# A change to a kernel

A Trainium2 kernel in Tile. Each change is traced through the code before it is run; then its result is given, and at the end why.

## The inputs

From the reference program:

~~~python
D_MODEL = 1024
BATCH = 1
SEQ = 512
DEPTH = 1
PLE_DIM = 256
MOBA_HEADS = 8
MOBA_HEAD_DIM = D_MODEL // 16
MOBA_WIDTH = MOBA_HEADS * MOBA_HEAD_DIM
MOBA_BLOCK = 256
MOBA_TOPK = 3
MOBA_Q_CHUNK = 64
RET_HEADS = 4
RET_HEAD_DIM = D_MODEL // 8
RET_WIDTH = RET_HEADS * RET_HEAD_DIM
RET_CHUNK = 256
MIX_WIDTH = MOBA_WIDTH + RET_WIDTH
IN_PROJ_WIDTH = 3 * MOBA_WIDTH + 4 * RET_WIDTH
SEQ_PAD_MULTIPLE = 256
D_FF = 2816
CONV_WIDTH = 3
RMS_EPS = 1e-6
GN_EPS = 1e-5
kernel_name = "hymba_moba_retnet_convffn_ple"
_drawn_inputs = setup_inputs
def setup_inputs(seed: int = 0) -> dict:
    key = jax.random.key(seed)
    ks = jax.random.split(key, 17)
    f32 = jnp.float32
    def nrm(k, shape, scale):
        return jax.random.normal(k, shape, f32) * scale
    def gain(k, shape):
        return 1.0 + 0.02 * jax.random.normal(k, shape, f32)
    return {
        "x": nrm(ks[0], (BATCH, SEQ, D_MODEL), 1.0),
        "p": nrm(ks[1], (DEPTH, BATCH, SEQ, PLE_DIM), 1.0),
        "attn_norm": gain(ks[2], (DEPTH, D_MODEL)),
        "w_in": nrm(ks[3], (DEPTH, D_MODEL, IN_PROJ_WIDTH), D_MODEL ** -0.5),
        "ret_norm": gain(ks[4], (DEPTH, RET_WIDTH)),
        "w_out": nrm(ks[5], (DEPTH, MIX_WIDTH, D_MODEL), MIX_WIDTH ** -0.5),
        "ffn_norm": gain(ks[6], (DEPTH, D_MODEL)),
        "w_up": nrm(ks[7], (DEPTH, D_MODEL, D_FF), D_MODEL ** -0.5),
        "w_gate": nrm(ks[8], (DEPTH, D_MODEL, D_FF), D_MODEL ** -0.5),
        "conv_w": nrm(ks[9], (DEPTH, CONV_WIDTH, D_FF), CONV_WIDTH ** -0.5),
        "conv_b": nrm(ks[10], (DEPTH, D_FF), 0.01),
        "w_down": nrm(ks[11], (DEPTH, D_FF, D_MODEL), D_FF ** -0.5),
        "ple_norm": gain(ks[12], (DEPTH, D_MODEL)),
        "w_ple": nrm(ks[13], (DEPTH, PLE_DIM, D_MODEL), PLE_DIM ** -0.5),
        "w_ple_gate": nrm(ks[14], (DEPTH, D_MODEL, D_MODEL), D_MODEL ** -0.5),
        "final_norm": gain(ks[15], (D_MODEL,)),
    }
def setup_inputs(seed=0):
    import zlib
    import numpy as np
    out = dict(_drawn_inputs(seed))
    spreads = {}
    factors = {'attn_norm': 3.098,
     'ret_norm': 7.192,
     'ffn_norm': 10.718,
     'conv_b': 31.787,
     'ple_norm': 200.0,
     'final_norm': 23.374,
     'p': 6.569,
     'w_ple': 6.536,
     'w_ple_gate': 8.0}
    for name, (base, spread) in spreads.items():
        noise = np.random.default_rng([zlib.crc32(name.encode()), seed]).standard_normal(out[name].shape)
        drawn = base * np.exp(spread * noise) if base else spread * noise
        out[name] = __import__('jax').numpy.asarray(drawn.astype(out[name].dtype))
    for name, factor in factors.items():
        out[name] = (out[name] * factor).astype(out[name].dtype)
    return out
~~~

## The kernel

This version passes the check below.

~~~python
from contextlib import ExitStack
import numpy as np
import concourse.bass as bass
import concourse.tile as tile
from concourse import mybir
from concourse.masks import make_identity
from concourse._compat import with_exitstack
F32 = mybir.dt.float32
F32R = mybir.dt.float32r
I32 = mybir.dt.int32
AF = mybir.ActivationFunctionType
ALU = mybir.AluOpType
AX = mybir.AxisListType
P = 128
T = 512
D = 1024
NT = T // P
ND = D // P
HM = 8
DH = 64
MW = HM * DH
HR = 4
DR = 128
RW = HR * DR
F = 2816
NF = F // P
PLE = 256
RMS_EPS = 1e-6
GN_EPS = 1e-5
NEG = -3.0e38
HEAP = 76
V_FFN, V_PLE, V_RET, V_CW, V_CB, V_ROWS = 0, 8, 16, 20, 86, 108
@with_exitstack
def hybrid_layer_kernel(ctx, tc, x, p, attn_norm, w_in, ret_norm, w_out, ffn_norm, w_up, w_gate,
                        conv_w, conv_b, w_down, ple_norm, w_ple, w_ple_gate, final_norm, decay, out):
    nc = tc.nc
    x, p, w_in, w_out, w_up, w_gate, w_down, w_ple, w_ple_gate = (
        x[0], p[0, 0], w_in[0], w_out[0], w_up[0], w_gate[0], w_down[0], w_ple[0], w_ple_gate[0])
    out = out[0]
    const = ctx.enter_context(tc.tile_pool(name="const", bufs=1))
    heap = ctx.enter_context(tc.tile_pool(name="heap", bufs=HEAP))
    wpool = ctx.enter_context(tc.tile_pool(name="wpool", bufs=1))
    small = ctx.enter_context(tc.tile_pool(name="small", bufs=4))
    psum = ctx.enter_context(tc.tile_pool(name="psum", bufs=8, space=bass.MemoryType.PSUM))
    n_of = {}
    def nm(s):
        n_of[s] = n_of.get(s, 0) + 1
        return f"{s}_{n_of[s]}"
    def h2k(s, dt=F32):
        return heap.tile([P, T], dt, tag="b2k", name=nm(s))
    def ps(s):
        return psum.tile([P, T], F32, tag="ps", name=nm(s))
    def sm(s, n=4, dt=F32):
        return small.tile([P, n], dt, tag=f"sm{n}", name=nm(s), bufs=12)
    def f(a):
        return a.bitcast(F32)
    def hi_of(src, s, scale=None):
        hi = h2k(s + "h", F32R)
        nc.scalar.activation(hi, src, AF.Copy, scale=1.0 if scale is None else scale)
        return hi
    def split(src, s):
        hi = hi_of(src, s)
        lo = h2k(s + "l", F32R)
        nc.vector.tensor_tensor(lo, src, f(hi), op=ALU.subtract)
        return hi, lo
    def split_scaled(src, g, s):
        hi = hi_of(src, s, scale=g)
        lo = h2k(s + "l", F32R)
        nc.vector.scalar_tensor_tensor(lo, src, g, f(hi), op0=ALU.mult, op1=ALU.subtract)
        return hi, lo
    def mm3(acc, a, b, first, last):
        nc.tensor.matmul(acc, a[0], b[0], start=first, stop=False)
        nc.tensor.matmul(acc, a[0], b[1], start=False, stop=False)
        nc.tensor.matmul(acc, a[1], b[0], start=False, stop=last)
    jobs, parts, ready, pindex = [], [], {}, {}
    def add_job(load, shape, keys, heaped=False):
        jobs.append([load, shape, None])
        for i, key in enumerate(keys):
            pindex[key] = len(parts)
            parts.append((key, len(jobs) - 1, i, heaped))
    def w_cols(keys, src, k0, nk, c0s, per=P):
        def load(raw):
            if all(b - a == per for a, b in zip(c0s, c0s[1:])):
                runs = [(0, len(c0s))]
            else:
                runs = [(j, 1) for j in range(len(c0s))]
            for j, n in runs:
                nc.sync.dma_start(raw[:, :, j * per:(j + n) * per],
                                  src[k0 * P:(k0 + nk) * P, c0s[j]:c0s[j] + n * per].rearrange("(k p) c -> p k c", p=P))
        add_job(load, (nk, len(c0s) * per, per), keys)
    def w_rows(keys, src, k0, c0, heaped=False):
        def load(raw):
            nc.sync.dma_start(raw, src[k0 * P:(k0 + 4) * P, c0:c0 + T].rearrange("(k p) c -> p k c", p=P))
        add_job(load, (4, T, 0), keys, heaped)
    issued, halved = [0], [0]
    def fetch(upto):
        while issued[0] < min(upto, len(jobs)):
            load, (nk, cols, _), _ = job = jobs[issued[0]]
            raw = wpool.tile([P, 2048], F32, tag="wr", name=nm("wr"), bufs=2)[:, :nk * cols]
            raw = raw.rearrange("p (k c) -> p k c", k=nk)
            load(raw)
            job[2] = raw
            issued[0] += 1
    def last_of(engine):
        return next(i for i in reversed(nc.cur_bb.bb.instructions) if i.engine == engine)
    def prepare(upto):
        while halved[0] < min(upto, len(parts)):
            key, j, i, heaped = parts[halved[0]]
            final = halved[0] + 1 == len(parts) or parts[halved[0] + 1][1] != j
            fetch(j + 2 if final else j + 1)
            (nk, cols, per), raw = jobs[j][1:]
            if heaped:
                ready[key] = split(raw[:, i, :], "wg")
            else:
                part = raw[:, :, i * per:(i + 1) * per] if per else raw[:, 2 * i:2 * i + 2, :]
                n, c = part.shape[1:]
                hi, lo = (wpool.tile([P, 1024], F32R, tag=tag, name=nm(tag), bufs=4)[:, :n * c].rearrange(
                    "p (k c) -> p k c", k=n) for tag in ("wh", "wl"))
                nc.scalar.activation(hi, part, AF.Copy)
                aside = key[0] in ("mv", "rq", "rk", "rg", "mq", "mk", "out") and key not in (("mv", 0), ("mv", 1))
                (nc.gpsimd if aside else nc.vector).tensor_tensor(lo, part, f(hi), op=ALU.subtract)
                ready[key] = (hi, lo)
            halved[0] += 1
    def need(key, ahead=1):
        prepare(pindex[key] + 1 + ahead)
        return ready.pop(key)
    QK = {"mq": 0, "mk": MW, "mv": 2 * MW, "rq": 3 * MW, "rk": 3 * MW + RW, "rv": 3 * MW + 2 * RW,
          "rg": 3 * MW + 3 * RW}
    for k in range(2):
        w_rows([("mv", 2 * k), ("mv", 2 * k + 1)], w_in, 4 * k, QK["mv"])
    feature_tiles = [(n, h) for h in range(HR) for n in ("rq", "rk", "rg")]
    feature_tiles += [(n, h) for h in range(HR) for n in ("mk", "mq")]
    for i in range(0, len(feature_tiles), 2):
        two = feature_tiles[i:i + 2]
        w_cols(two, w_in, 0, ND, [QK[n] + P * h for n, h in two])
        if i >= 16:
            w_cols([("out", 1, i // 2 - 8)], w_out, 4, 4, [256 * (i // 2 - 8)], 256)
    w_cols([("out", 1, 2), ("out", 1, 3)], w_out, 4, 4, [512, 768], 256)
    for g in range(2):
        w_cols([("out", 0, 2 * g), ("out", 0, 2 * g + 1)], w_out, 0, 4, [512 * g, 512 * g + 256], 256)
    HALVES = ((0, 12), (12, 10))
    for h, (f0, nf) in enumerate(HALVES):
        for ft in range(f0, f0 + nf, 2):
            w_cols([("up", ft), ("up", ft + 1)], w_up, 0, ND, [ft * P, (ft + 1) * P])
            w_cols([("gate", ft), ("gate", ft + 1)], w_gate, 0, ND, [ft * P, (ft + 1) * P])
        for g in range(4):
            for kc in range(2):
                if h == 1 and g >= 2 and kc == 1:
                    w_rows([("pg", 0, 4 * (g - 2) + j) for j in range(4)], w_ple_gate, 4 * (g - 2), 0, True)
                w_cols([("down", h, kc, 2 * g), ("down", h, kc, 2 * g + 1)], w_down, f0 + kc * nf // 2, nf // 2,
                       [256 * g, 256 * g + P])
    for k in range(2):
        w_rows([("pg", 1, 4 * k + j) for j in range(4)], w_ple_gate, 4 * k, T, True)
    ident = const.tile([P, P], F32, name="ident")
    make_identity(nc, ident)
    xn, vraw = [], []
    grow = const.tile([ND, P], F32, name="grow")
    nc.gpsimd.dma_start(grow, attn_norm[0].rearrange("(r c) -> r c", c=P))
    for k in range(ND):
        t = h2k("xn")
        nc.sync.dma_start(t.rearrange("p (t c) -> p t c", t=NT),
                          x[:, k * P:(k + 1) * P].rearrange("(t p) c -> p t c", p=P))
        xn.append(t)
        t = h2k("vraw")
        nc.sync.dma_start(t, w_in[k * P:(k + 1) * P, QK["rv"]:QK["rv"] + RW])
        vraw.append(t)
    ones = const.tile([P, 1], F32, name="ones")
    nc.vector.memset(ones, 1.0)
    blank = h2k("blank", F32R)
    nc.vector.memset(f(blank), 0.0)
    warm = ps("warm")
    for i in range(6):
        nc.tensor.matmul(warm, blank[:, :P], blank, start=True, stop=True)
    nc.scalar.activation(blank[:, :P], f(blank[:, :P]), AF.Copy)
    vrow = const.tile([V_ROWS, P], F32, name="vrow")
    for r, a in ((V_FFN, ffn_norm), (V_PLE, ple_norm), (V_RET, ret_norm)):
        v = a[0].rearrange("(r c) -> r c", c=P)
        nc.sync.dma_start(vrow[r:r + v.shape[0], :], v)
    nc.sync.dma_start(vrow[V_CW:V_CB, :], conv_w[0].rearrange("j (r c) -> (j r) c", c=P))
    nc.sync.dma_start(vrow[V_CB:V_ROWS, :], conv_b[0].rearrange("(r c) -> r c", c=P))
    fetch(2)
    gv_ps = ps("gv")
    nc.tensor.transpose(gv_ps[:, :ND], grow, ident[:ND, :ND])
    gv = const.tile([P, ND], F32, name="gv")
    nc.vector.tensor_copy(gv, gv_ps[:, :ND])
    def rsqrt(total, n, scale, eps, s):
        v = sm(s + "v", n)
        nc.vector.tensor_scalar(v, total, scale, eps, op0=ALU.mult, op1=ALU.add)
        return rsqrt_of(v, n, s)
    def rsqrt_of(v, n, s):
        sh = sm(s + "s", n, I32)
        nc.vector.tensor_scalar(sh, v.bitcast(I32), 1, None, op0=ALU.logical_shift_right)
        half = sm(s + "f", n)
        nc.vector.tensor_scalar(half, v, -0.5, None, op0=ALU.mult)
        y0 = sm(s + "y", n, I32)
        nc.vector.tensor_scalar(y0, sh, -1.0, float(0x5F3759DF), op0=ALU.mult, op1=ALU.add)
        y = y0.bitcast(F32)
        for i in range(3):
            t = sm(s + "t", n)
            if n == 1:
                nc.vector.scalar_tensor_tensor(t, y, half, y, op0=ALU.mult, op1=ALU.mult)
            else:
                nc.vector.tensor_tensor(t, y, y, op=ALU.mult)
                nc.vector.tensor_tensor(t, t, half, op=ALU.mult)
            y2 = sm(s + "y", n)
            nc.vector.scalar_tensor_tensor(y2, t, 1.5, y, op0=ALU.add, op1=ALU.mult)
            y = y2
        return y
    def row_of(y, s):
        r = ps(s)
        for t in range(NT):
            nc.tensor.transpose(r[:, t * P:(t + 1) * P], y[:, t:t + 1].to_broadcast([P, P]), ident)
        return r
    def column_sums(sq, s):
        r = ps(s)
        for t in range(NT):
            nc.tensor.matmul(r[:, t:t + 1], sq[:, t * P:(t + 1) * P], ones, start=True, stop=True)
        return r[:, :NT]
    xT, h1 = [], []
    ss = const.tile([P, ND, NT], F32, name="ss")
    def enter(k):
        tp = ps("xt")
        for t in range(NT):
            nc.tensor.transpose(tp[:, t * P:(t + 1) * P], xn[k][:, t * P:(t + 1) * P], ident)
        wh = hi_of(vraw[k], "rvw")
        g = gv[:, k:k + 1]
        hi = hi_of(tp, "h1", scale=g)
        r = h2k("xT")
        nc.scalar.activation(r, tp, AF.Copy)
        xT.append(r)
        wl, lo = h2k("rvwl", F32R), h2k("h1l", F32R)
        nc.vector.tensor_tensor(wl, vraw[k], f(wh), op=ALU.subtract)
        nc.vector.scalar_tensor_tensor(lo, tp, g, f(hi), op0=ALU.mult, op1=ALU.subtract)
        h1.append((hi, lo))
        return wh, wl
    def sum_squares(k):
        sq = h2k("sq")
        nc.gpsimd.tensor_tensor(sq, xn[k], xn[k], op=ALU.mult)
        nc.vector.tensor_reduce(ss[:, k, :], sq.rearrange("p (t c) -> p t c", t=NT), axis=AX.X, op=ALU.add)
    def token_tile(k, t):
        return h1[k][0][:, t * P:(t + 1) * P], h1[k][1][:, t * P:(t + 1) * P]
    rv_acc = [ps("rv") for _ in range(NT)]
    w_next = enter(0)
    for k in range(ND):
        w = w_next
        if k + 1 < ND:
            w_next = enter(k + 1)
        if k + 2 == ND:
            with tc.issue_after(last_of(mybir.EngineType.Activation)), tc.issue_after(last_of(mybir.EngineType.DVE)):
                prepare(2)
        for t in range(NT):
            mm3(rv_acc[t], token_tile(k, t), w, k == 0, k == ND - 1)
        sum_squares(k)
    tot = sm("tot")
    nc.vector.tensor_reduce(tot, ss.rearrange("p k t -> p t k"), axis=AX.X, op=ALU.add)
    r1 = const.tile([P, NT], F32, name="r1")
    nc.vector.tensor_copy(r1, rsqrt(tot, NT, 1.0 / D, RMS_EPS, "r1"))
    vec_ps = ps("vec")
    nc.tensor.transpose(vec_ps[:, :V_ROWS], vrow, ident[:V_ROWS, :V_ROWS])
    vec = const.tile([P, V_ROWS], F32, name="vec")
    nc.scalar.activation(vec, vec_ps[:, :V_ROWS], AF.Copy)
    def g_of(row):
        return vec[:, row:row + 1]
    base = h2k("base")
    nc.gpsimd.iota(base, pattern=[[1, T]], base=-384, channel_multiplier=-1, allow_small_or_imprecise_dtypes=True)
    nc.gpsimd.affine_select(base, base, pattern=[[-1, T]], base=384, channel_multiplier=1,
                            compare_op=ALU.is_ge, fill=NEG)
    mv_acc = []
    rv, mv = [], []
    for kk in range(4):
        w = need(("mv", kk))
        for t in range(NT):
            if kk == 0:
                mv_acc.append(ps("mv"))
            for k in (2 * kk, 2 * kk + 1):
                mm3(mv_acc[t], token_tile(k, t), (w[0][:, k % 2, :], w[1][:, k % 2, :]), k == 0, k == ND - 1)
        a = h2k("va")
        nc.scalar.activation(a, rv_acc[kk], AF.Copy, scale=r1[:, kk:kk + 1])
        mean = sm("vm")
        nc.vector.tensor_reduce(mean, a.rearrange("p (h e) -> p h e", h=HR), axis=AX.X, op=ALU.add)
        nc.vector.tensor_scalar(mean, mean, 1.0 / DR, None, op0=ALU.mult)
        c = h2k("vc")
        for h in range(HR):
            nc.vector.tensor_scalar(c[:, h * DR:(h + 1) * DR], a[:, h * DR:(h + 1) * DR], mean[:, h:h + 1], None,
                                    op0=ALU.subtract)
        rv.append(split(c, "rv"))
        if kk == 2:
            r1p = row_of(r1, "r1p")
            r1b = h2k("r1b")
            nc.scalar.activation(r1b, r1p, AF.Copy)
    mix = [None] * ND
    HALF = (slice(0, DH), slice(DH, 2 * DH))
    qs, sil = {}, {}
    def project(name, i):
        w = need((name, i))
        acc = ps("pj")
        for k in range(ND):
            mm3(acc, (w[0][:, k, :], w[1][:, k, :]), h1[k], k == 0, k == ND - 1)
        t = h2k("pt")
        nc.vector.scalar_tensor_tensor(t, acc, DH ** -0.5 if name == "mq" else 1.0, r1b, op0=ALU.mult, op1=ALU.mult)
        if name == "rg":
            sil[i] = h2k("sil")
            nc.scalar.activation(sil[i], t, AF.Silu)
        elif name == "mq":
            two = [h2k("mq2", F32R) for _ in range(2)]
            if i == 0:
                for e in range(2):
                    nc.scalar.activation(two[e][HALF[e]], t[HALF[e]], AF.Copy)
                    nc.vector.tensor_tensor(two[e][HALF[1 - e]], t[HALF[e]], f(two[e][HALF[e]]), op=ALU.subtract)
            both = split(t, "mq") if i else ()
            for e in range(2):
                for part, half in zip(both, HALF):
                    nc.sync.dma_start(f(two[e][half]), f(part[HALF[e]]))
            qs[name, i] = two
        elif name == "mk":
            both = split(t, "mk")
            two = [[h2k("mk2", F32R) for _ in range(2)] for _ in range(2)]
            for part, tiles in zip(both, two):
                for e in range(2):
                    for half in HALF:
                        nc.sync.dma_start(f(tiles[e][half]), f(part[HALF[e]]))
            qs[name, i] = two
        else:
            qs[name, i] = split(t, name)
    corner = []
    for i in range(3):
        corner.append([h2k("corner", F32R) for _ in range(2)])
        for t in corner[i]:
            nc.gpsimd.memset(f(t[:, 256:384] if i == 2 else t[:, :P]), 0.0)
    rs, rt, decs = {}, {}, {}
    def ret_decay(h):
        decs[h] = h2k("dec")
        nc.sync.dma_start(decs[h], decay[h])
    def ret_scores(h):
        q, k = qs.pop(("rq", h)), qs.pop(("rk", h))
        dec = decs.pop(h)
        if h + 1 < HR:
            ret_decay(h + 1)
        rs[h] = []
        for kt in range(NT):
            q0 = min(kt, 2) * P
            own = kt * P
            s = ps("rs")
            mm3(s[:, q0:], (k[0][:, own:own + P], k[1][:, own:own + P]), (q[0][:, q0:], q[1][:, q0:]), True, True)
            t = h2k("rt")
            nc.vector.tensor_tensor(t[:, own:], s[:, own:], dec[:, :T - own], op=ALU.mult)
            hi, lo = corner[2] if kt == NT - 1 else (h2k("rh", F32R), h2k("rl", F32R))
            nc.scalar.activation(hi[:, own:], t[:, own:], AF.Copy)
            nc.vector.tensor_tensor(lo[:, own:], t[:, own:], f(hi[:, own:]), op=ALU.subtract)
            rs[h].append((hi, lo))
    def ret_values(h):
        o = ps("ro")
        vc = slice(h * DR, (h + 1) * DR)
        for kt, (hi, lo) in enumerate(rs.pop(h)):
            q0 = min(kt, 2) * P
            mm3(o[:, q0:], (rv[kt][0][:, vc], rv[kt][1][:, vc]), (hi[:, q0:], lo[:, q0:]), kt == 0, kt == NT - 1)
        sq = h2k("rsq")
        nc.scalar.activation(sq, o, AF.Square)
        t1 = h2k("rt1")
        nc.vector.scalar_tensor_tensor(t1, o, g_of(V_RET + h), sil[h], op0=ALU.mult, op1=ALU.mult)
        rt[h] = sq, t1
    def ret_sums(h):
        sq, t1 = rt[h]
        rt[h] = rsqrt(column_sums(sq, "rcs"), NT, 1.0 / DR, GN_EPS, "rr"), t1
    def ret_gate(h):
        y, t1 = rt.pop(h)
        t2 = h2k("rt2")
        nc.vector.tensor_tensor(t2, row_of(y, "rrow"), t1, op=ALU.mult)
        mix[MW // P + h] = split(t2, "mx")
    biases, probs, probsT, pair = {}, {}, {}, {}
    def moba_bias(h):
        biases[h] = h2k("bias")
        nc.gpsimd.tensor_scalar(biases[h], base, 2.0 ** -(h + 1), None, op0=ALU.mult)
    def softmax(s, h, qt, e):
        keys = P * (qt + 1)
        least = sm("ml", 1)
        nc.vector.tensor_tensor_reduce(e, s[:, :keys], biases[h][:, T - keys:], scale=-1.0,
                                       scalar=3.4e38, op0=ALU.add, op1=ALU.min, accum_out=least)
        total = sm("mt", 1)
        nc.scalar.activation(e, e, AF.Exp, bias=least, scale=-1.0, accum_out=total)
        inv = sm("mi", 1)
        nc.vector.reciprocal(inv, total)
        nc.vector.tensor_scalar(e, e, inv, None, op0=ALU.mult)
    def moba_scores(g, b, step):
        q, (kh, kl) = qs["mq", g], qs["mk", g]
        if step == 0:
            probs[g, b] = {}
            if b == 0:
                pair[g] = [h2k("me") for _ in range(2)]
        pr, both = probs[g, b], pair[g]
        for qt in (2 * b + step,):
            keys = P * (qt + 1)
            wide = max(keys, 256)
            ss = [ps("ms") for _ in range(2)]
            own = slice(qt * P, (qt + 1) * P)
            for e in range(2):
                nc.tensor.matmul(ss[e][:, :wide], q[e][:, own], kh[e][:, :wide], start=True, stop=False)
                nc.tensor.matmul(ss[e][:, :wide], q[e][:, own], kl[e][:, :wide], start=False, stop=True)
            for e in range(2):
                if b == 0:
                    pr[e, qt] = both[e][:, qt * P:qt * P + keys]
                else:
                    pr[e, qt] = h2k("me")[:, :keys]
                softmax(ss[e], 2 * g + e, qt, pr[e, qt])
        if step == 0:
            return
        if b == 1:
            del qs["mq", g], qs["mk", g], pair[g]
            for e in range(2):
                del biases[2 * g + e]
        elif g + 1 < HM // 2:
            for e in range(2):
                moba_bias(2 * g + 2 + e)
    def moba_turn(g, b, e):
        pr = probs[g, b]
        if e == 0:
            probsT[g, b] = []
        if True:
            for kp in range(b, -1, -1):
                tp = ps("mp")
                hi, lo = corner[e] if kp == b else (h2k("mph", F32R), h2k("mpl", F32R))
                c0 = P if kp == b else 0
                for kt, c in ((2 * kp + 1, 0), (2 * kp, 256)):
                    for i in range(2):
                        qt = 2 * b + i
                        if kt <= qt:
                            nc.tensor.transpose(tp[:, c + i * P:c + (i + 1) * P], pr[e, qt][:, kt * P:(kt + 1) * P],
                                                ident)
                nc.scalar.activation(hi[:, c0:], tp[:, c0:], AF.Copy)
                nc.vector.tensor_tensor(lo[:, c0:], tp[:, c0:], f(hi[:, c0:]), op=ALU.subtract)
                probsT[g, b].append((e, kp, hi, lo))
    def moba_values(g, b):
        o = ps("mo")
        for e, kp, hi, lo in probsT.pop((g, b)):
            acc = o[:, e * 256:(e + 1) * 256]
            for kt, c in ((2 * kp + 1, 0), (2 * kp, 256)):
                v = mv[kt][g // 2][:, (2 * (g % 2) + e) * P:(2 * (g % 2) + e + 1) * P]
                nc.tensor.matmul(acc, v, hi[:, c:c + 256], start=kt == 2 * b + 1, stop=False)
                nc.tensor.matmul(acc, v, lo[:, c:c + 256], start=False, stop=kt == 0)
        if b == 0:
            mix[g] = (h2k("mxh", F32R), h2k("mxl", F32R))
        hi, lo = (m[:, b * 256:(b + 1) * 256] for m in mix[g])
        rest, t = h2k("mr"), h2k("mt")
        for e in range(2):
            acc = o[:, e * 256:(e + 1) * 256]
            nc.scalar.activation(rest[HALF[e], :256], acc[HALF[1 - e]], AF.Copy)
            nc.vector.tensor_tensor(t[HALF[e], :256], acc[HALF[e]], rest[HALF[e], :256], op=ALU.add)
        nc.scalar.activation(hi, t[:, :256], AF.Copy)
        nc.vector.tensor_tensor(lo, t[:, :256], f(hi), op=ALU.subtract)
    wout = {}
    def out_half(half, dt):
        if dt % 2 == 0:
            wout[half] = need(("out", half, dt // 2))
        w = wout[half]
        c = slice((dt % 2) * P, (dt % 2 + 1) * P)
        acc = ps("ou")
        for k in range(4):
            mm3(acc, (w[0][:, k, c], w[1][:, k, c]), mix[4 * half + k], k == 0, k == 3)
        return acc
    def out_two(dt, ks, accs=None):
        if accs is None:
            wout[dt] = need(("out", 0, dt // 2))
        accs = accs or [ps("ou") for _ in range(2)]
        for i in range(2):
            c = slice(i * P, (i + 1) * P)
            for k in ks:
                mm3(accs[i], (wout[dt][0][:, k, c], wout[dt][1][:, k, c]), mix[k], k == 0, k == 3)
        return accs
    def out_first(dt):
        acc = out_half(1, dt)
        t = h2k("x1p")
        nc.vector.tensor_tensor(t, acc, xT[dt], op=ALU.add)
        xT[dt] = t
    pT, wp, pw = [], {}, {}
    ple_in = {}
    def ple_load():
        for c in range(2):
            for k in range(2):
                t = ple_in["w", c, k] = h2k("wpr")
                nc.sync.dma_start(t, w_ple[k * P:(k + 1) * P, c * T:(c + 1) * T])
        for j in range(2):
            t = ple_in["p", j] = h2k("pn")
            nc.sync.dma_start(t.rearrange("p (t c) -> p t c", t=2),
                              p[j * 256:(j + 1) * 256, :].rearrange("(t p) c -> p t c", p=P))
    def ple_turn(j):
        tp = ps("pt")
        for t in range(NT):
            c = (t % 2) * PLE + j * P
            nc.tensor.transpose(tp[:, t * P:(t + 1) * P], ple_in["p", t // 2][:, c:c + P], ident)
        pT.append(split(tp, "pT"))
    def ple_weights(c, k):
        w = ple_in.pop(("w", c, k))
        hi = hi_of(w, "wp")
        lo = h2k("wpl", F32R)
        nc.gpsimd.tensor_tensor(lo, w, f(hi), op=ALU.subtract)
        wp[c, k] = hi, lo
    def ple_product(t, c):
        acc = ps("pw")
        for k in range(2):
            mm3(acc, (pT[k][0][:, t * P:(t + 1) * P], pT[k][1][:, t * P:(t + 1) * P]), wp[c, k], k == 0, k == 1)
        pw[t, c] = h2k("pw")
        nc.scalar.activation(pw[t, c], acc, AF.Copy)
    def moba_v(t):
        mv.append([h2k("mv", F32R) for _ in range(2)])
        for g in range(HM // 2):
            acc = mv_acc[t][:, g * P:(g + 1) * P].rearrange("p (e d) -> p e d", e=2)
            v = mv[t][g // 2][:, (g % 2) * 256:(g % 2 + 1) * 256].rearrange("p (s d) -> p s d", s=4)
            hi, lo = v[:, 0:4:3, :], v[:, 1:3, :]
            nc.scalar.activation(hi, acc, AF.Copy, scale=r1[:, t:t + 1])
            nc.vector.scalar_tensor_tensor(lo, acc, r1[:, t:t + 1], f(hi), op0=ALU.mult, op1=ALU.subtract)
    ret_decay(0)
    project("rq", 0)
    moba_v(0)
    project("rk", 0)
    moba_v(1)
    moba_v(2)
    project("rg", 0)
    tiles = feature_tiles[3:15]
    for h in range(HR):
        ret_scores(h)
        project(*tiles[3 * h])
        ret_values(h)
        if h == 0:
            moba_v(3)
        if h:
            ret_gate(h - 1)
        project(*tiles[3 * h + 1])
        ret_sums(h)
        project(*tiles[3 * h + 2])
        if h == 1:
            for e in range(2):
                moba_bias(e)
    ple_load()
    big = [lambda n=n, h=h: project(n, h) for n, h in feature_tiles[15:]]
    mid = [lambda dt=dt: out_first(dt) for dt in range(ND)]
    few = [lambda t=t, c=c: ple_product(t, c) for c in range(2) for t in range(NT)]
    fills = [[big[0]], [], []]
    for i in range(1, 5):
        fills += [[big[i]], mid[i - 1:i], []]
    fills += [[mid[4], few[0]], [mid[5]], [few[1]], [mid[6], few[2]], [mid[7]], [few[3]], [few[4]], [few[5]], [],
              [few[6]], [few[7]], [], [], [], []]
    out_accs = {}
    for i in range(HM + 2):
        for step in range(2):
            if i < HM:
                moba_scores(i // 2, i % 2, step)
            for go in fills[3 * i + step] if step == 0 else []:
                go()
        if i == 0:
            ret_gate(HR - 1)
        if i == HM + 1:
            out_accs[0] = out_two(0, range(3))
        if i >= 2:
            moba_values((i - 2) // 2, i % 2)
        for e in range(2):
            if 1 <= i <= HM:
                moba_turn((i - 1) // 2, (i - 1) % 2, e)
            for go in fills[3 * i + 1 + e]:
                go()
        if 1 <= i < 5:
            ple_weights((i - 1) // 2, (i - 1) % 2)
        if i in (2, 3):
            ple_turn(i - 2)
    out_accs[2] = out_two(2, range(3))
    for dt in range(0, 4, 2):
        out_two(dt, [3], out_accs[dt])
    def squares(t, sums):
        sq = h2k("sq")
        nc.scalar.activation(sq, t, AF.Square)
        if sums is None:
            return sq
        s2 = h2k("sqs")
        nc.vector.tensor_tensor(s2, sums, sq, op=ALU.add)
        return s2
    x1, h2, sums = [], [], None
    def next_norm(dt):
        h2.append(split_scaled(x1[dt], g_of(V_FFN + dt), "h2"))
    for dt in range(ND):
        acc = out_accs[dt // 2 * 2][dt % 2] if dt < 4 else out_half(0, dt)
        t = h2k("x1")
        nc.vector.tensor_tensor(t, acc, xT[dt], op=ALU.add)
        x1.append(t)
        if dt:
            next_norm(dt - 1)
    next_norm(ND - 1)
    for t in x1:
        sums = squares(t, sums)
    wup = {}
    def up_gate(name, ft, ks=range(ND), acc=None):
        if acc is None:
            acc = ps(name)
            wup[ft] = need((name, ft))
        w = wup[ft]
        for k in ks:
            mm3(acc, (w[0][:, k, :], w[1][:, k, :]), h2[k], k == 0, k == ND - 1)
        return acc
    def activate(ft, up, gate):
        u = wpool.tile([P, T + 2], F32, tag="u", name=nm("u"), bufs=2)
        nc.gpsimd.memset(u[:, 0:2], 0.0)
        nc.vector.tensor_tensor(u[:, 2:], up, r2b, op=ALU.mult)
        c = h2k("c")
        nc.scalar.activation(c, u[:, 2:], AF.Identity, scale=g_of(V_CW + 2 * NF + ft), bias=g_of(V_CB + ft))
        c1 = h2k("c1")
        nc.vector.scalar_tensor_tensor(c1, u[:, 1:T + 1], g_of(V_CW + NF + ft), c, op0=ALU.mult, op1=ALU.add)
        c2 = h2k("c2")
        nc.vector.scalar_tensor_tensor(c2, u[:, 0:T], g_of(V_CW + ft), c1, op0=ALU.mult, op1=ALU.add)
        ge = h2k("ge")
        nc.scalar.activation(ge, c2, AF.Gelu_apprx_tanh)
        ga = h2k("ga")
        nc.vector.tensor_tensor(ga, gate, r2b, op=ALU.mult)
        a = h2k("a")
        nc.vector.tensor_tensor(a, ge, ga, op=ALU.mult)
        return split(a, "ac")
    first_ups = [up_gate("up", i, range(ND - 1)) for i in range(2)]
    for i in range(2):
        up_gate("up", i, [ND - 1], first_ups[i])
    r2 = rsqrt(column_sums(sums, "cs2"), NT, 1.0 / D, RMS_EPS, "r2")
    first_gate = up_gate("gate", 0)
    r2p = row_of(r2, "r2p")
    r2b = h2k("r2b")
    nc.scalar.activation(r2b, r2p, AF.Copy)
    sums = None
    h3, x2 = [], x1
    for h, (f0, nf) in enumerate(HALVES):
        act = []
        for ft in range(f0, f0 + nf, 2):
            ups = first_ups if ft == 0 else [up_gate("up", ft + i) for i in range(2)]
            for i in range(2):
                act.append(activate(ft + i, ups[i], up_gate("gate", ft + i) if ft + i else first_gate))
        nk = nf // 2
        for g in range(4):
            accs = [ps("dn") for _ in range(2)]
            for kc in range(2):
                for i in range(2):
                    w = need(("down", h, kc, 2 * g + i))
                    for k in range(nk):
                        mm3(accs[i], (w[0][:, k, :], w[1][:, k, :]), act[kc * nk + k], kc == 0 and k == 0,
                            kc == 1 and k == nk - 1)
            for i in range(2):
                dt = 2 * g + i
                t = h2k("x2")
                nc.vector.tensor_tensor(t, accs[i], x1[dt], op=ALU.add)
                x1[dt] = t
            if h == 1:
                for i in range(2):
                    t = x1[2 * g + i]
                    h3.append(split_scaled(t, g_of(V_PLE + 2 * g + i), "h3"))
                    sums = squares(t, sums)
    fn = [h2k("fn") for _ in range(2)]
    with tc.issue_after(last_of(mybir.EngineType.SP)):
        for c in range(2):
            nc.sync.dma_start(fn[c], final_norm[None, c * T:(c + 1) * T].to_broadcast([P, T]))
    wg, x3, mean = {}, {}, {}
    def gate_product(t, c, lo, hi, acc=None, ks=range(ND)):
        acc = ps("pg") if acc is None else acc
        for k in ks:
            w = wg[c, k]
            mm3(acc[:, lo:hi], (h3[k][0][:, t * P:(t + 1) * P], h3[k][1][:, t * P:(t + 1) * P]),
                (w[0][:, lo:hi], w[1][:, lo:hi]), k == 0, k == ND - 1)
        return acc
    def x2_back(t, c):
        tp = ps("x2t")
        for i in range(4):
            nc.tensor.transpose(tp[:, i * P:(i + 1) * P], x2[4 * c + i][:, t * P:(t + 1) * P], ident)
        return tp
    def finish(t, c, accs, xt, cuts):
        s, m, sq = h2k("sg"), h2k("sm"), h2k("fsq")
        y = x3[t, c] = h2k("x3")
        cols = [slice(*cut) for cut in cuts]
        for acc, v in zip(accs, cols):
            nc.scalar.activation(s[:, v], acc[:, v], AF.Sigmoid, scale=r3[:, t:t + 1])
        for v in cols:
            nc.vector.tensor_tensor(m[:, v], s[:, v], pw[t, c][:, v], op=ALU.mult)
            nc.vector.tensor_tensor(y[:, v], m[:, v], xt[:, v], op=ALU.add)
            before, mean[t] = mean.get(t, RMS_EPS), sm("fm", 1)
            nc.vector.tensor_tensor_reduce(sq[:, v], y[:, v], y[:, v], scale=1.0 / D, scalar=before, op0=ALU.mult,
                                           op1=ALU.add, accum_out=mean[t])
        if len(cuts) == 1:
            yn = x3[t, c] = h2k("x3n")
            nc.gpsimd.tensor_tensor(yn, y, fn[c], op=ALU.mult)
    for k in range(ND):
        wg[0, k] = need(("pg", 0, k), 0)
    for c in range(2):
        for t in range(NT):
            if c == 0:
                for k in (2 * t, 2 * t + 1):
                    wg[1, k] = need(("pg", 1, k), 0)
            cuts = [(0, 256), (256, T)] if (t, c) == (NT - 1, 1) else [(0, T)]
            if (t, c) == (0, 0):
                early = [gate_product(i, 0, 0, T, None, range(ND - 1)) for i in range(2)]
                for i in range(2):
                    gate_product(i, 0, 0, T, early[i], [ND - 1])
                r3 = rsqrt(column_sums(sums, "cs3"), NT, 1.0 / D, RMS_EPS, "r3")
            last = (t, c) == (NT - 1, 1)
            xt = x2_back(t, c) if last else None
            if c == 0 and t < 2:
                accs = [early[t]]
            else:
                accs = [gate_product(t, c, *cut) for cut in cuts]
            xt = xt or x2_back(t, c)
            finish(t, c, accs, xt, cuts)
            if c == 0:
                continue
            o = [h2k("o") for _ in range(2)]
            r4 = rsqrt_of(mean[t], 1, "r4")
            if not last:
                for i in range(2):
                    nc.gpsimd.tensor_scalar(o[i], x3[t, i], r4, None, op0=ALU.mult)
            else:
                nc.scalar.activation(o[0], x3[t, 0], AF.Copy, scale=r4)
                for q in range(2):
                    v = slice(q * 256, (q + 1) * 256)
                    nc.vector.scalar_tensor_tensor(o[1][:, v], x3[t, 1][:, v], r4, fn[1][:, v],
                                                   op0=ALU.mult, op1=ALU.mult)
                    nc.sync.dma_start(out[t * P:(t + 1) * P, T + v.start:T + v.stop], o[1][:, v])
                nc.scalar.dma_start(out[t * P:(t + 1) * P, :T], o[0])
                break
            for i in range(2):
                nc.sync.dma_start(out[t * P:(t + 1) * P, i * T:(i + 1) * T], o[i])
    before = None
    for ins in list(nc.cur_bb.bb.instructions):
        if ins.engine != mybir.EngineType.PE:
            continue
        if before is not None:
            tc.add_manual_dep(ins, before.name, mybir.DependencyInfo(
                mybir.DependencyClass.NoSync, mybir.DependencyReason.DATA), reason="program order")
        before = ins
def decay_table():
    h = np.arange(HR, dtype=np.float64)
    lg = np.log1p(-np.exp2(-5.0 - h))
    d = np.arange(T)[None, :] - np.arange(P)[:, None]
    t = np.where(d >= 0, np.exp(lg[:, None, None] * np.maximum(d, 0)), 0.0) * DR ** -0.5
    return np.ascontiguousarray(t.astype(np.float32))
_INS = ["x", "p", "attn_norm", "w_in", "ret_norm", "w_out", "ffn_norm", "w_up", "w_gate", "conv_w", "conv_b",
        "w_down", "ple_norm", "w_ple", "w_ple_gate", "final_norm"]
def kernel(**inputs):
    import concourse.bacc as _bacc
    from concourse.bass_utils import run_bass_kernel_spmd as _run
    nc = _bacc.Bacc("TRN2", target_bir_lowering=False, num_devices=1)
    arrays, args = {}, []
    for name in _INS:
        a = np.ascontiguousarray(inputs[name])
        arrays[f"in_{name}_dram"] = a
        args.append(nc.dram_tensor(f"in_{name}_dram", a.shape, mybir.dt.from_np(a.dtype), kind="ExternalInput").ap())
    dec = decay_table()
    arrays["decay_dram"] = dec
    args.append(nc.dram_tensor("decay_dram", dec.shape, F32, kind="ExternalInput").ap())
    args.append(nc.dram_tensor("out_0_dram", (1, T, D), F32, kind="ExternalOutput").ap())
    with tile.TileContext(nc, schedule_with_timeline_sim=True) as tc:
        hybrid_layer_kernel(tc, *args)
    r = _run(nc, [arrays], core_ids=[0])
    return r.results[0]["out_0_dram"]
~~~

## The check

Each version is built for the chip and then run in the instruction-level simulator with its race detector on. The run must end, and the outputs must be finite and agree with the reference within bounds. A version can fail by a data race, a semaphore race, a deadlock, NaN or inf, wrong values, a read of memory that it has not written, or a refusal by the build. The simulator fills memory that was never written with NaN and refuses most reads of bytes that still belong to an earlier tile. Tile gives a tile its slot at its first write; tiles of one tag take their slots in the order in which the code first writes them, while other ready work may be reordered; a deadlock over slots is found when the kernel is built.

## Change 1, to the kernel above

~~~diff
--- before.py
+++ after.py
@@ -28,7 +28,7 @@
 RMS_EPS = 1e-6
 GN_EPS = 1e-5
 NEG = -3.0e38
-HEAP = 76
+HEAP = 72
 V_FFN, V_PLE, V_RET, V_CW, V_CB, V_ROWS = 0, 8, 16, 20, 86, 108
 @with_exitstack
 def hybrid_layer_kernel(ctx, tc, x, p, attn_norm, w_in, ret_norm, w_out, ffn_norm, w_up, w_gate,
@@ -96,7 +96,7 @@
     def fetch(upto):
         while issued[0] < min(upto, len(jobs)):
             load, (nk, cols, _), _ = job = jobs[issued[0]]
-            raw = wpool.tile([P, 2048], F32, tag="wr", name=nm("wr"), bufs=2)[:, :nk * cols]
+            raw = wpool.tile([P, 2048], F32, tag="wr", name=nm("wr"), bufs=3)[:, :nk * cols]
             raw = raw.rearrange("p (k c) -> p k c", k=nk)
             load(raw)
             job[2] = raw
@@ -155,7 +155,7 @@
     make_identity(nc, ident)
     xn, vraw = [], []
     grow = const.tile([ND, P], F32, name="grow")
-    nc.gpsimd.dma_start(grow, attn_norm[0].rearrange("(r c) -> r c", c=P))
+    nc.scalar.dma_start(grow, attn_norm[0].rearrange("(r c) -> r c", c=P))
     for k in range(ND):
         t = h2k("xn")
         nc.sync.dma_start(t.rearrange("p (t c) -> p t c", t=NT),
@@ -179,6 +179,12 @@
     nc.sync.dma_start(vrow[V_CW:V_CB, :], conv_w[0].rearrange("j (r c) -> (j r) c", c=P))
     nc.sync.dma_start(vrow[V_CB:V_ROWS, :], conv_b[0].rearrange("(r c) -> r c", c=P))
     fetch(2)
+    def turned(k):
+        tp = ps("xt")
+        for t in range(NT):
+            nc.tensor.transpose(tp[:, t * P:(t + 1) * P], xn[k][:, t * P:(t + 1) * P], ident)
+        return tp
+    turned_first = turned(0)
     gv_ps = ps("gv")
     nc.tensor.transpose(gv_ps[:, :ND], grow, ident[:ND, :ND])
     gv = const.tile([P, ND], F32, name="gv")
@@ -219,9 +225,7 @@
     xT, h1 = [], []
     ss = const.tile([P, ND, NT], F32, name="ss")
     def enter(k):
-        tp = ps("xt")
-        for t in range(NT):
-            nc.tensor.transpose(tp[:, t * P:(t + 1) * P], xn[k][:, t * P:(t + 1) * P], ident)
+        tp = turned(k) if k else turned_first
         wh = hi_of(vraw[k], "rvw")
         g = gv[:, k:k + 1]
         hi = hi_of(tp, "h1", scale=g)
~~~

### Trace

1. Hunks.
- `HEAP` goes from 76 to 72: pool `heap`, tag `b2k`, [128,512] fp32, 2048 B per partition per slot.
- Tag `wr` goes from 2 to 3 bufs, 8192 B each.
- The `grow` load moves from the GpSimd queue to the ACT queue.
- New `turned(k)`; `turned(0)` is issued before the `gv_ps` transpose. Tag `ps`, 8 banks.
- `enter(0)` uses `turned_first`; k ≥ 1 calls `turned(k)`.

2. SBUF. Freed: 4×2048 = 8192 B. Added: 8192 B for `wr`. The new total is heap 147456 + wr 24576 = 172032 B; the old is 155648 + 16384 = 172032 B. The total is unchanged.

3. `grow` DMA. Source `attn_norm[0]` viewed as [8,128] fp32, destination fp32 SBUF. The Trainium skill, "DMA: Bandwidth & Descriptors", ties only cast and accumulate to GpSimd and lets ACT issue plain copies. Its reader `nc.tensor.transpose(gv_ps[:, :ND], grow, ...)` comes later in code, and Tile adds the wait. The DMA has no input dependency, so no wait for its data can stall ACT.

4. `turned(0)`. It reads `xn[0]` (loaded in the `xn` loop above) and `ident` (`make_identity`), both written earlier in code. It writes 4×128 columns, the whole bank. PSUM first-write order: warm, xt0, gv, then xt1 in `enter(1)`, rv×4 at k=0, xt2.
 Does the chained PE order close a cycle? Two of the three readers of xt0 need `gv`, which needs the `gv_ps` transpose, which follows xt0 on PE. That transpose needs only a free bank and `grow`, with at most 3 of 8 banks in use. Peak at k=0 is warm, gv, xt0, xt1 and four rv = 8, and warm and gv are released by then. In later trips: 4 rv + 2 xt. `tp` has the same readers as before.

5. `wr`. `fetch` follows `j + 2 if final else j + 1`, unchanged. A third slot only lets a load start earlier.

6. Heap: does the set that must be alive exceed 72? Counted at candidate peaks.
 MoBA loop, long-lived tiles: xT 8, h1 16 (until the last `project`, big[4] = mq3, in fills[12], i=4 step 0), r1b 1, base 1, corner 6, mv 8. That makes 40. `rv` is released after `ret_values(3)`.
 mix[4..7] are 8 tiles, read by `out_first` through mid[7]: 48.

7. Trip i=3 (g=1, b=1). feature_tiles[12..14] = mk0, mq0, mk1; big = mq1, mk2, mq2, mk3, mq3, at fills[0], [3], [6], [9], [12].
- ple_in w: (0,0) and (0,1) were split at i=1 and i=2, giving wp 4 tiles; raw (1,0) and (1,1) add 2.
- pT[0] 2 tiles, and the ple p tiles 2 (read until `ple_turn(1)` at the end of i=3). PLE total 10, running 58.
- mix[0], allocated at i=2: 2, running 60.
- qs g=1: mq 2 + mk 4 = 6, running 66. Biases 2, 3: 68.
- qs g=2: mk2 4 + mq2 2 = 6, running 74.

 This is already above 72, so lifetimes must be taken by last reader.

8. Refinement at `project(mk,3)`, fills[9], after `moba_scores(1,1,0)`.
- qs g=1 is still read by step 1 (qt=3), which is after mk3's matmuls on PE, so those 6 stay.
- Biases 2 and 3 are read by the step-1 softmax.
- mk2 and mq2 were first written at i=1 and i=2, before the `pt` tile of mk3 in tag order, and are read at i=4.
- pair[1] 2 tiles: `moba_turn(1,0)` comes later in i=3. Step 0 `me` adds 2.

 This would give 78, above the passing 76, so some count is wrong.

9. Resolving it. fills = [[big0],[],[]], then for i in 1..4 [[big i], mid[i-1:i], []], which confirms the indices. The error is the length of `tiles = feature_tiles[3:15]`: the first list has 12 entries (rq, rk, rg ×4), so [12..19] = mk0, mq0, mk1, mq1, mk2, mq2, mk3, mq3. Hence big = [15:] = mq1, mk2, mq2, mk3, mq3, as used. So the indices stand.
 Recount of the rest: xT 8, h1 16, r1b, base (last read by `moba_bias(6,7)` at i=4) = 26; corner[2] ends with `ret_values(3)`, so corner is 4, giving 30; mv 8, 38. The corrected figures are 2 lower: 76 before mk3's own tiles, which still exceeds the passing budget if the order were strict.
 Tiles never read: none of mk's four is idle, since kh[e] and kl[e] are all used. The first writes of `mk2`/`mq2` tiles are DMAs behind slot waits, and the stated rule orders them before later tiles.

10. The hand count lands at or above 76 near i=3, so it cannot be exact, and the residual error is not located. Even with several tiles overcounted, the mandatory set exceeds 72. Releases at that point need PE work (scores step 1, `moba_turn`, i=4 scores) that the "program order" chain places behind matmuls waiting on newly allocated tiles.

11. Weighing. Steps 2–5 close. The heap cut removes four slots where the count shows little or no slack. The forecast is a slot deadlock in the MoBA loop around i=3, found at build. The uncertainty is the unresolved overcount.

Verdict before the run: it deadlocks (chance of passing: 30 in 100).

### Result

The version deadlocked.

~~~text
DeadlockException: Deadlock detected!
Tile u_3_3277 (needed by I-3278, InstMemset from kernel.py::603) is waiting for a slot of tag 'u' of pool 'wpool' (bufs=2); all of that tag's slots are held by u_1_3119, u_2_3167.
Tile mt_13_1938 (needed by I-1940, InstTensorTensor from kernel.py::451) is waiting for a slot of tag 'b2k' of pool 'heap' (bufs=72); all of that tag's slots are held by base_1_419, bias_3_1693, bias_4_1695, bias_5_1922, bias_6_1924, corner_1_602, corner_2_603, corner_3_606, corner_4_607, h1h_1_147, h1h_2_162, h1h_3_192, h1h_4_222, h1h_5_252, h1h_6_282, h1h_7_312, h1h_8_342, h1l_1_152, h1l_2_167, h1l_3_197, h1l_4_227, h1l_5_257, h1l_6_287, h1l_7_317, h1l_8_347, me_7_1843, me_8_1844, mk2_10_1768, mk2_11_1769, mk2_12_1770, mk2_5_1586, mk2_6_1587, mk2_7_1588, mk2_8_1589, mk2_9_1767, mq2_3_1663, m [cut]
Tile ms_15_2074 (needed by I-2076, InstMatmult from kernel.py::401) is waiting for a slot of tag 'ps' of pool 'psum' (bufs=8); all of that tag's slots are held by mo_1_1926, mp_4_1951, mp_6_1981, ms_13_2003, ms_14_2004, ou_2_1960, pj_19_2031, pt_19_1994.
Tile wh_29_2479 (needed by I-2481, InstActivation from kernel.py::119) is waiting for a slot of tag 'wh' of pool 'wpool' (bufs=4); all of that tag's slots are held by wh_25_2027, wh_26_2129, wh_27_2133, wh_28_2346.
Tile wr_19_2994 (needed by I-2995, InstDMACopy from kernel.py::88) is waiting for a slot of tag 'wr' of pool 'wpool' (bufs=3); all of that tag's slots are held by wr_16_2344, wr_17_2766, wr_18_2873.
If the tiles on a line above must be live at the same time, raise bufs= for their tag or give some of them another tag.
  line 753, in kernel: with tile.TileContext(nc, schedule_with_timeline_sim=True) as tc:
~~~

## Trying a fix

Steps 10 and 11 found it, one trip late: at i=2, `moba_values(0, 0)` asks for `mt_13` (twelve softmax totals precede it) while all 72 `b2k` slots are held. `HEAP` must return to 76; its 8192 B can come from the fourth `wh` and `wl` slots.

~~~diff
--- before.py
+++ after.py
@@ -29,5 +29,5 @@
 GN_EPS = 1e-5
 NEG = -3.0e38
-HEAP = 72
+HEAP = 76
 V_FFN, V_PLE, V_RET, V_CW, V_CB, V_ROWS = 0, 8, 16, 20, 86, 108
 @with_exitstack
@@ -115,5 +115,5 @@
                 part = raw[:, :, i * per:(i + 1) * per] if per else raw[:, 2 * i:2 * i + 2, :]
                 n, c = part.shape[1:]
-                hi, lo = (wpool.tile([P, 1024], F32R, tag=tag, name=nm(tag), bufs=4)[:, :n * c].rearrange(
+                hi, lo = (wpool.tile([P, 1024], F32R, tag=tag, name=nm(tag), bufs=3)[:, :n * c].rearrange(
                     "p (k c) -> p k c", k=n) for tag in ("wh", "wl"))
                 nc.scalar.activation(hi, part, AF.Copy)
~~~

Heap order is that of the passing kernel, so 76 slots serve again. Space is unchanged: heap gains 8192 B, `wh` and `wl` give up 4096 B each, and `wr` keeps three slots. The new risk is three weight slots: each part's third predecessor must end on PE before that part's first use. That holds, including `out` 1 0 before `out` 1 1 and `out` 0 0 before `out` 0 3. Passing is likely. Chance of passing: 88 in 100.

The patched version passed the check.

The pass confirms that 76 heap slots and three `wh` and `wl` slots suffice; the patched version was not run on a chip. The patch cures the fault for the check. It gives up the heap cut and one slot of prepared weights per tag, while the third `wr` slot, the ACT load and the early transpose stay. "`HEAP` must return to 76" says too much: 73 to 75 were not tried.

## Why change 1 failed

The deciding rule is Tile's: a slot is given at first write, in code order within a tag, so the first write of every later `b2k` tile waits behind the one that stalls, `t` in `moba_values(0, 0)`.

A recount from the code gives 72 tiles held there: `base` 1, biases 4, corners 4, `h1` 16, `xT` 8, `r1b` 1, `mv` 8, `mix[4..7]` 8, `mk2` 8, `mq2` 4, `me` 2, PLE 7 and `rest` 1.

The other half is in PSUM. PE runs ahead until the eight banks are full, and the code empties `mo_1` through `t` and the other seven into heap tiles first written after `t`. The step-1 scores of i=3 then get no bank, yet their matmuls are the last readers of some g=1 q/k tiles, so those slots stay held.

Before the change, four more slots gave `t` room, so its bank could be emptied.

On a chip. The build stops while the instructions are being ordered, so no program exists and nothing reaches a chip.

The trace in hindsight. The forecast was right. Step 10 decided it, on a count it admitted was unresolved, and without the PSUM half of the cycle.
- Step 11, "around i=3": half right: the heap write that stalls is at i=2, while PE stops at `ms_15`, the step-1 scores of i=3.
- Step 7, "Biases 2, 3: 68": four biases are live, since `moba_bias` for heads 4 and 5 runs at i=2 step 1; that makes 70.
- Steps 7 to 9 also omit the four `mph`/`mpl` tiles of `moba_turn(0, 1, e)`, written at i=2 and read by `moba_values(0, 1)` after both score steps of i=3. The "unresolved overcount" of step 11 thus leaves out an undercount.
- Step 8, "so some count is wrong": counts were indeed off (corners, biases), but this does not follow from the total: a program-order count may exceed 76, because PE runs ahead and frees tiles. Step 10 repeats the inference in "so it cannot be exact".
- Step 9, "The error is the length of `tiles`": that slice and the indices were right, as the step itself then finds. Its 76 only equals the passing budget; the count exceeds it only with mk3's own tiles.
- Step 10, "waiting on newly allocated tiles": those scores wait for a PSUM bank.

The failed run settles that 72 is too few for this order; the patched version shows that 76 is enough.

To carry over. When a change cuts `bufs` of a shared Tile tag, count the live tiles at each first write and follow how far PE can run ahead to release some. Check whether the PSUM banks fill with tiles whose evacuation needs that same tag.
